# A change to a kernel

A Trainium2 kernel in raw Bass. Each change is traced through the code before it is run; then its result is given, and at the end why.

## The inputs

From the reference program:

~~~python
D_MODEL = 1024
BATCH = 1
SEQ = 512
DEPTH = 2
D_NSA = 512
D_LRU = 512
D_CONV = 512
D_MIX = D_NSA + D_LRU + D_CONV
HEAD_DIM = 64
N_HEADS = D_NSA // HEAD_DIM
N_KV = 2
N_REP = N_HEADS // N_KV
KV_W = N_KV * HEAD_DIM
L_CMP = 32
S_CMP = 16
CMP_HIDDEN = 256
L_SLC = 64
K_SEL = 16
WINDOW = 512
Q_BLOCK = 128
N_BRANCH = 3
ROPE_THETA = 10000.0
LRU_BLOCKS = 8
LRU_BLOCK_W = D_LRU // LRU_BLOCKS
LRU_CONV = 4
LRU_C = 8.0
CONV_K = 31
EPS = 1e-6
NEG = -1e30
FORCE = 1e4
COL_SIZES = (D_NSA, KV_W, KV_W, KV_W, KV_W, KV_W, KV_W, N_HEADS * N_BRANCH,
             D_NSA, D_LRU, D_LRU, D_CONV, D_CONV, D_CONV)
N_IN = D_NSA * 2 + KV_W * 6 + N_HEADS * N_BRANCH + D_LRU * 2 + D_CONV * 3
GRID_W = 64
MEM_LEN = 256
NEG_2 = -1e30
A_HEADS = 8
A_KV_HEADS = 2
B_HEADS = 8
B_KV_HEADS = 2
B_WINDOW = 128
C_HEADS = 8
C_Q_RANK = 256
C_KV_RANK = 128
C_NOPE = 64
C_ROPE = 32
C_V = 64
D_HEADS = 8
D_WIN_R = 8
D_WIN_C = 16
X_HEADS = 4
X_HEAD_DIM = 128
IN_AB = sum(AB_SIZES)
def setup_inputs(seed=0):
    out = dict(first_inputs(seed))
    for name, value in second_inputs(seed + 1).items():
        if name != "x":
            out[name + "_2"] = value
    return out
def setup_inputs(seed=0):
    import zlib
    import numpy as np
    out = dict(_drawn_inputs(seed))
    spreads = {}
    factors = {'norm_g': 3.485,
     'b_gate': 8.0,
     'cmp_pos': 8.0,
     'lru_b_a': 8.0,
     'lru_b_i': 8.0,
     'conv_dw_b': 3.587,
     'conv_ln_g': 6.511,
     'conv_ln_b': 7.163,
     'g_mix_2': 3.475,
     'g_qa_2': 8.0,
     'g_ka_2': 8.0,
     'sink_b_2': 64.0,
     'g_cq_2': 8.0,
     'g_ckv_2': 8.0,
     'rpb_d_2': 6.407,
     'g_xq_2': 7.287,
     'g_mem_2': 4.42}
    for name, (base, spread) in spreads.items():
        noise = np.random.default_rng([zlib.crc32(name.encode()), seed]).standard_normal(out[name].shape)
        drawn = base * np.exp(spread * noise) if base else spread * noise
        out[name] = __import__('jax').numpy.asarray(drawn.astype(out[name].dtype))
    for name, factor in factors.items():
        out[name] = (out[name] * factor).astype(out[name].dtype)
    return out
~~~

## The kernel

This version passes the check below. Parts that the changes do not touch are left out, as marked.

~~~python
from contextlib import ExitStack
import numpy as np
import concourse.bass as bass
from concourse import mybir
F32 = mybir.dt.float32
F32R = mybir.dt.float32r
I32 = mybir.dt.int32
ALU = mybir.AluOpType
ACT = mybir.ActivationFunctionType
AX = mybir.AxisListType
P = 128
T = 512
NT = T // P
D = 1024
DC = D // P
LAYERS = 2
HD = 64
# ... lines 18 to 50 left out
class Strip:
    def __init__(self, part, kind, idx, weight, layer, col, chunks, operand, width=P, cols=T, twice=False, stat=None):
        self.part, self.kind, self.idx, self.weight, self.layer = part, kind, idx, weight, layer
# ... lines 54 to 57 left out
        if kind in HEAD_KINDS:
            first = col - P * idx + HD * idx
# ... lines 60 to 62 left out
        self.at, self.k, self.m, self.w, self.strip = at, k, m, w, strip
        self.whole = strip.whole
        self.pool = not self.whole and not (strip.part[0] in ("XK", "XV") and k)
def plan():
    strips = []
    def add(*a, **k):
        strips.append(Strip(*a, **k))
    for l in range(LAYERS):
        for c in range(4):
            for kind in ("z_lru", "u_lru", "glu_b", "glu_a", "z_conv"):
                add(("A", l), kind, c, "w_in", l, COLS[kind] + P * c, DC, ("h1", l))
        b = [("k_c", 0), ("v_c", 0), ("q", 0), ("c", 0, 0), ("q", 1), ("c", 0, 1), ("q", 2), ("d", 0), ("q", 3), ("c", 1, 0),
             ("k_s", 0), ("c", 1, 1), ("v_s", 0), ("d", 1), ("k_w", 0), ("g", 0), ("v_w", 0),
             ("z_nsa", 0), ("z_nsa", 1), ("z_nsa", 2), ("z_nsa", 3)]
        for kind, *i in b:
# ... lines 78 to 81 left out
            else:
                add(("B", l), kind, i[0], "w_in", l, COLS[kind] + P * i[0], DC, ("h1", l))
        for c in range(4):
            add(("PW", l), "pw2", c, "conv_w_pw2", l, P * c, 4, ("un", l))
        for c in range(DC):
            add(("OUT", l), "resid", c, "w_out", l, P * c, 12, ("mix", l), stat=("h1", l + 1) if l + 1 < LAYERS else ("h2", 0))
    for l in range(LAYERS):
# ... lines 89 to 98 stand in the diff
            for c in range(2):
                add(("DN", 0), "cq", c, "w_in_cd_2", 0, P * c, DC, ("h2", l))
            add(("DN", 0), "ckv", 0, "w_in_cd_2", 0, 256, DC, ("h2", l))
            add(("DN", 0), "krope", 0, "w_in_cd_2", 0, 320, DC, ("h2", l), width=96)
            for half in range(2):
                for kind, col in (("qd", 416), ("kd", 928), ("vd", 1440)):
                    for c in range(2):
                        add(("DN", half), kind, c, "w_in_cd_2", 0, col + P * (2 * half + c), DC, ("h2", l))
            for half in range(2):
                for i in range(4):
                    add(("C", half), "uq", i, "w_uq_2", 0, 96 * (4 * half + i), 2, ("cq",), width=96)
                    add(("C", half), "ukv", i, "w_ukv_2", 0, P * (4 * half + i), 1, ("ckv",))
            for c in range(DC):
                add(("OUT2", l), "resid", c, "w_out_cd_2", 0, P * c, DC, ("mix2", l), stat=("h3", l))
        for c in range(4):
            add(("XK", l), "xk", c, "w_xkv_2", l, P * c, DC, ("mem", l), cols=MEM)
        for c in range(4):
            add(("XV", l), "xv", c, "w_xkv_2", l, 512 + P * c, DC, ("mem", l), cols=MEM)
        for c in range(4):
            add(("XQ", l), "xq", c, "w_xq_2", l, P * c, DC, ("h3", l))
        for c in range(DC):
# ... lines 120 to 128 left out
    at, pieces = 0, []
# ... lines 130 to 166 left out
def build(nc, stream, x_in, mem_in, pos_in, par_in, const_in, extra_in, lruw_in, bias_in, out, counts):
    STRIPS, PIECES, _ = plan()
    new = {}
    first_pass = counts is None
    with ExitStack() as ctx:
# ... lines 172 to 178 left out
        def mark(topic, key=None, by=1):
            seen = new.setdefault(topic, {})
            seen["#"] = seen.get("#", 0) + by
            assert key is None or key not in seen, (topic, key)
            if key is not None:
                seen[key] = seen["#"]
            return sem(topic), by
        def after(topic, key=None):
            if key is None:
                return sem(topic), new[topic]["#"]
            if first_pass:
                return sem(topic), 1
            return sem(topic), counts[topic][key]
# ... lines 192 to 197 left out
        side_hi = sb("side_hi", [P, 11, T], F32R)
        side_lo = sb("side_lo", [P, 11, T], F32R)
# ... lines 200 to 204 left out
        cos_t = sb("cos_t", [P, T])
        sin_t = sb("sin_t", [P, T])
# ... lines 207 to 214 left out
        CONV_W = 4 * (PAD + T)
        conv_area = sb("conv_area", [P, CONV_W + 5 * T])
        u_conv = conv_area[:, 0:CONV_W].rearrange("p (c t) -> p c t", c=4)
        acc = conv_area[:, CONV_W:CONV_W + 4 * T].rearrange("p (c t) -> p c t", c=4)
        TEMP = 11 * T
        temp = sb("temp", [P, TEMP])
        def tmp(i, n=T):
            return temp[:, i * T:i * T + n]
        bank = [ctx.enter_context(nc.psum_tensor(f"bank{i}", [P, T], F32)) for i in range(8)]
        def C(name):
            a, w = CONST_AT[name]
            return consts[:, a:a + w]
# ... lines 227 to 253 left out
        def tiles(part):
            kind = part[0]
            out = []
            def qk(hi, lo, chunk, rows, cols):
                return hi[rows, chunk, cols], lo[rows, chunk, cols]
            if kind == "NSA":
                for j in range(4):
                    for i, br in [(None, 0)] + [(i, br) for i in range(NT) for br in (1, 2)]:
                        for r in range(2):
                            h = j + 4 * r
                            rows = slice(HD * r, HD * r + HD)
                            t = dict(scale=HD ** -0.5, sink=None, size=18, width=HD, y=ybuf[:, j, :], chunks=[j], r=r)
                            if br == 0:
                                qs = [slice(P * b, P * b + P) for b in range(NT)]
                                t.update(q=[qk(side_hi, side_lo, j, rows, q) for q in qs], k=(kc_hi[rows, r, :], kc_lo[rows, r, :]),
                                         nk=NT * CMP_PAD, mask=C("cmp_mask"), pos=r, gate=gates[:, :, 3 * h], cmp=True,
                                         pv=[(vcz[:, b, r, :], q) for b, q in enumerate(qs)])
                            else:
                                qs, nk = slice(P * i, P * i + P), P * (i + 1)
                                t.update(q=qk(side_hi, side_lo, j, rows, qs), k=qk(side_hi, side_lo, 3 + br, rows, slice(0, nk)),
                                         nk=nk, mask=C("causal")[:, 384 - P * i:384 - P * i + nk], pos=2 + 4 * i + 2 * (br - 1) + r,
# ... lines 275 to 280 stand in the diff
                for j in range(len(heads) // 2):
                    for i in range(NT):
                        for r in range(2):
                            h = j + 4 * r if kind in ("A2", "B2") else 2 * j + r
                            qs = slice(P * i, P * i + P)
# ... lines 286 to 293 stand in the diff
                                    a = P * (lo - i + 1)
                                    mask = extra("band")[:, a:a + P * (hi - lo)]
                                    sink = PR("sink", 0, h)
                                    yc = 4 + j
                            elif kind == "C2":
                                rows = slice(0, 96)
                                q = qk(side_hi, side_lo, h, rows, qs)
                                v, kchunk, scale, yc = h, 4 + h, 96 ** -0.5, 2 * half + j
                            else:
                                q = qk(side_hi, side_lo, j, rows, qs)
                                v, kchunk, yc = h, 4 + j, 4 + 2 * half + j
                                mask = bias_t[:, h, 7 - 2 * i:15 - 2 * i, :].rearrange("p a b -> p (a b)")
                            k = qk(side_hi, side_lo, kchunk, rows, ks)
                            nk = ks.stop - ks.start
                            pv = [vz[:, v, ks.start // P + b, :] for b in range(nk // P)]
                            out.append(dict(q=q, k=k, nk=nk, mask=mask, scale=scale, sink=sink, gate=None, pv=pv, cmp=False, r=r,
                                            size=2, pos=r, width=HD, y=ybuf[:, yc, qs], chunks=[yc], qs=slice(0, P), start=True, stop=True))
            else:
                for pair in range(2):
                    for i in range(NT):
                        for r in range(2):
                            h = 2 * pair + r
                            qs = slice(P * i, P * i + P)
# ... lines 317 to 331 left out
        sq, sq_sum = [acc[:, 0, :], acc[:, 1, :]], acc[:, 2, :]
        mem_sq, mem_sq_sum = [tmp(0, MEM), tmp(1, MEM)], tmp(2, MEM)
        u_lru, xc, lr, li, la, gb = tmp(0, T + 3), temp[:, T + 8:2 * T + 8], temp[:, 2 * T + 8:3 * T + 8], \
            temp[:, 3 * T + 8:4 * T + 8], temp[:, 4 * T + 8:5 * T + 8], temp[:, 5 * T + 8:6 * T + 8]
        lruw = temp[:, 6 * T + 8:6 * T + 8 + 8 * P].rearrange("p (c m) -> p c m", c=8)
        raws, raw = [tmp(0), tmp(1), tmp(5), tmp(8)], [tmp(0), tmp(1)]
        rt, rr = tmp(2), tmp(3)
        vraw = [tmp(4), tmp(5)]
# ... lines 340 to 344 left out
        hs, hm, vcb = [tmp(6), tmp(7)], tmp(5), tmp(9)
        krb = tmp(10)
        E = [tmp(i) for i in range(E_RING)]
        PT = [tmp(E_RING + i) for i in range(PT_RING)]
        gbuf = [tmp(0), tmp(1)]
        upb, actf = tmp(2), tmp(3)
        mstd = tmp(5, MEM)
# ... lines 352 to 361 stand in the diff
                return [(C("rot"), "cmp")]
            if s.kind == "uq":
                return [(extra("rotc"), s.idx)]
            if s.kind == "krope":
                return [(extra("rotc"), "krope")]
            return []
        UNITS = []
# ... lines 369 to 373 left out
        PROGRAM = [("tables",)]
        for l in range(LAYERS):
            PROGRAM += [("norm", ("h1", l), "norm_g", l), ("strips", ("A", l)), ("strips", ("B", l)), ("end",),
                        ("attend", ("NSA", l)), ("split", ("mix", l), (7,)), ("strips", ("PW", l))]
            if l == 1:
                PROGRAM += [("tables2", "2d")]
# ... lines 380 to 388 stand in the diff
                    PROGRAM += ([("bias", 1)] if half else []) + [("strips", ("DN", half)), ("end",), ("attend", ("D2", half))]
                for half in range(2):
                    PROGRAM += [("strips", ("C", half)), ("end",)]
                    if half == 1:
                        PROGRAM += [("mem", l)]
                    PROGRAM += [("attend", ("C2", half))]
            PROGRAM += [("split", ("mix2", l), (7,)), ("strips", ("OUT2", l)), ("strips", ("XK", l)), ("strips", ("XV", l)),
                        ("norm", ("h3", l), "g_xq", l), ("strips", ("XQ", l)), ("end",), ("attend", ("X2", l)),
                        ("split", ("mix3", l), (2, 3)), ("strips", ("XO", l)), ("norm", ("h4", l), "g_ffn", l)]
            for half in range(2):
                PROGRAM += [("strips", ("FF", l, half)), ("strips", ("DOWN", l, half))]
                if (l, half) == (0, 0):
                    PROGRAM += [("tables2", "c")]
        PROGRAM += [("final",)]
        FACTOR = {}
        for l in range(LAYERS):
            FACTOR.update({("A", l): ("h1", l), ("AB", 0) if l == 0 else ("DN", 0): ("h2", l), ("XK", l): ("mem", l),
# ... lines 406 to 410 left out
        LAST_USE = {("h2", 0): part_range(STRIPS, ("OUT", 1))[-1], ("h1", 1): part_range(STRIPS, ("OUT", 0))[-1],
                    ("h2", 1): part_range(STRIPS, ("FF", 0, 1))[-1]}
# ... lines 413 to 415 left out
        DEFER = {PROGRAM[i][1] for i in range(len(PROGRAM) - 1) if PROGRAM[i][0] == "strips" and PROGRAM[i + 1][0] == "norm"
                 and PROGRAM[i][1][0] in ("OUT", "XO", "DOWN")}
        BEFORE_ATTENTION = {PROGRAM[i][1] for i in range(len(PROGRAM) - 1) if PROGRAM[i][0] == "strips" and PROGRAM[i + 1][0] == "end"
                            and PROGRAM[i][1][0] != "PW"}
        FOLLOWS = {}
        for i, step in enumerate(PROGRAM):
            if step[0] == "attend":
                FOLLOWS[step[1]] = next(part_range(STRIPS, st[1])[0] for st in PROGRAM[i:] if st[0] == "strips")
        TURNS = [s.n for s in STRIPS if s.kind in ("v_s", "v_w", "v", "vd", "ukv", "xv")]
        for i, n in enumerate(TURNS):
            STRIPS[n].turn = i
        ATT, Y_GROUP, at_tile, at_group = {}, {}, 0, 0
        held = {}
# ... lines 429 to 435 stand in the diff
                    t["bank"] = banks[(at_tile - ts[0]["a"]) % len(banks)]
                    t["held"] = held.get(t["bank"])
                    held[t["bank"]] = at_tile
                    t["first"], t["last"] = t["pos"] == 0, t["pos"] == t["size"] - 1
                    at_tile += 1
                    at_group += t["last"]
                    for c in t["chunks"]:
                        Y_GROUP[family, c] = t["g"]
                ATT[step[1]] = ts
        ENDS = 0
        for i, step in enumerate(PROGRAM):
            if step[0] == "end":
                PROGRAM[i] = ("end", ENDS)
# ... lines 449 to 463 left out
        def mixed_chunk(name, k):
            if name[0] == "mix":
                return (4, 0, 8)[k // 4] + k % 4
            return (k + 4) % 8 if name == ("mix2", 1) else k
        def extras(part):
            ex = {}
            def at(i, *stage):
                ex.setdefault(i, []).append(stage)
            kind = part[0]
            if kind == "NSA":
# ... lines 474 to 477 left out
                for c in range(4):
                    at(14 + c, "ln_centre", l, c)
                    at(37 + c, "ln_scale", l, c)
                    at(72 + c // 2, "ln_silu", l, c)
                    at(74 + c // 2, "ln_split", l, c)
                    at(48 + c, "split", ("mix", l), c)
                at(30, "ln_var", l)
                at(32, "ln_factor", l)
# ... lines 486 to 496 stand in the diff
                at(16, "split", ("mix2", 1), 6)
            elif kind == "X2":
                for k in range(2):
                    at(16 + k, "split", ("mix3", part[1]), k)
            return ex
        LN_MEAN, LN_V, LN_R, LN_T = small[:, 76:80], small[:, 64:68], small[:, 68:72], small[:, 72:76]
        def sums_of(name):
            m, f = name[0] == "mem", name[0] == "first"
            a = 64 + 12 * (m or f)
            n = (MEM if m else T) // P
            if f:
                buf, total = [u_conv[:, 0, PAD:], u_conv[:, 1, PAD:]], u_conv[:, 2, PAD:]
            else:
                buf, total = (mem_sq, mem_sq_sum) if m else (sq, sq_sum)
# ... lines 511 to 518 stand in the diff
                return vraw[s.idx], (2 * s.idx, 2 * s.idx + 1)
# ... lines 520 to 525 stand in the diff
        def head_sums(n):
            k = STRIPS[n].kind
            w = 2 if k in ("qn", "kn") else 1
            a = 88 + 24 * (n % 2)
            return (w, {"cq": 256, "ckv": P}.get(k, HD)) + tuple(small[:, a + 8 * i:a + 8 * i + NT * w] for i in range(3))
        def first_strip(name):
            return next(s.n for s in STRIPS if s.operand == name)
        def ends_norm(s):
            return s.kind in ("qn", "kn", "ckv") or s.kind == "cq" and s.idx == 1
# ... lines 535 to 546 left out
            return small[:, at:at + w], small[:, at + SUMS:at + SUMS + w]
        def pair_rows(t):
            at = T * (t["a"] % E_RING)
            return temp[:, at:at + 2 * T].rearrange("p (r c) -> p r c", r=2)[:, :, 0:NT * CMP_PAD].rearrange("p r (b n) -> p r b n", b=NT)
        def MX(a):
# ... lines 552 to 557 stand in the diff
                return side_hi[:, c, :], side_lo[:, c, :]
            if s.kind == "kd":
                return side_hi[:, 4 + s.idx, :], side_lo[:, 4 + s.idx, :]
            c, a = 4 + s.idx // 2, MEM * (s.idx % 2)
            return side_hi[:, c, a:a + MEM], side_lo[:, c, a:a + MEM]
# ... lines 563 to 601 left out
        def _(pe):
# ... lines 603 to 606 left out
            def factor_sum(name):
# ... lines 608 to 610 left out
                pe.wait_ge(*after("squares_added", (name, DC - 1)))
# ... lines 612 to 627 left out
            def strip(n, fresh, between):
                s = STRIPS[n]
                if n >= 2:
                    pe.wait_ge(*after("strip_taken", n - 2))
# ... lines 632 to 654 left out
            def side(n):
# ... lines 656 to 660 left out
                if s.n in TURNS:
                    src, _ = turn_src(s)
                    pe.wait_ge(*after("strip_taken", n))
# ... lines 664 to 668 left out
                if s.kind == "cmp2" and s.idx == 1:
                    pe.wait_ge(*after("strip_taken", n))
# ... lines 671 to 688 left out
            def rotate(n):
                s = STRIPS[n]
                for u in s.units:
                    rot, _ = UNITS[u]
                    pe.wait_ge(*after("head_normed" if s.kind in ("qn", "kn") else "strip_taken", n))
                    if u >= 1:
                        pe.wait_ge(*after("rope_taken", u - 1))
                    rows = 96 if s.kind in ("uq", "krope") else P
# ... lines 697 to 727 left out
            def attend(part):
# ... lines 729 to 757 left out
                def value(t, b):
# ... lines 759 to 761 left out
                    if t["cmp"]:
                        v, qs = t["pv"][b]
# ... lines 764 to 784 left out
                for i in range(len(ts) + OUT_LAG + 1):
# ... lines 786 to 794 left out
                    for stage in between.get(i, ()):
                        extra_stage(*stage)
            def extra_stage(kind, l, c=None):
                if kind in ("ln_sum", "ln_var"):
                    pe.wait_ge(*after("ln_added" if kind == "ln_sum" else "ln_squares", l))
                    for i in range(NT):
                        ins = pe.matmul(bank[0][:, i:i + 1], u_conv[:, 0, PAD + P * i:PAD + P * i + P], C("ones")[:, 0:1], start=True, stop=True)
                    ins.then_inc(*mark(kind, l))
                elif kind in ("ln_spread", "ln_spread_factor"):
                    pe.wait_ge(*after("ln_mean" if kind == "ln_spread" else "ln_factor", l))
                    f = LN_MEAN if kind == "ln_spread" else LN_R
                    for i in range(NT):
# ... lines 807 to 813 stand in the diff
                pe.wait_ge(*after("part_ended", ("D", k)))
            seen = set()
            for step in PROGRAM:
                kind = step[0]
                if kind == "strips":
                    rng = part_range(STRIPS, step[1])
                    name = FACTOR.get(step[1])
# ... lines 821 to 828 left out
                elif kind == "attend":
                    attend(step[1])
                elif kind == "end":
# ... lines 832 to 836 left out
        def _(act):
# ... lines 838 to 850 left out
            def high(name, k, src, scale=1.0):
                act.activation(operand(name, k)[0], src, ACT.Copy, scale=scale).then_inc(*mark("operand_high", (name, k)))
            def square(name, c, src):
# ... lines 854 to 856 left out
                act.activation(total if c == 0 else buf[c % 2], src, ACT.Square).then_inc(*mark("squares", (name, c)))
            def norm(name, g, l, last):
                if name in LAST_USE:
                    act.wait_ge(*after("weights_used", last_of(LAST_USE[name])))
                for c in range(DC):
# ... lines 862 to 867 left out
                    else:
                        act.wait_ge(*after("strip_taken", SOURCE[name][c]))
# ... lines 870 to 880 left out
            def factor_copy(name):
                _, _, nt, _, _, _, _ = sums_of(name)
                act.wait_ge(*after("factor_spread", name))
                act.activation(mstd if name[0] == "mem" else rstd[:, :], bank[7][:, 0:P * nt], ACT.Copy).then_inc(*mark("factor_in", name))
            def evac(n):
                s = STRIPS[n]
                k = s.kind
                if k in ("z_lru", "z_conv", "z_nsa"):
                    c = s.idx + {"z_nsa": 0, "z_lru": 4, "z_conv": 8}[k]
                    act.wait_ge(*after("strip_taken", n))
                    act.activation(ybuf[:, c, :], ybuf[:, c, :], ACT.Silu).then_inc(*mark("z_silu", n))
                elif k == "glu_b":
                    act.wait_ge(*after("strip_taken", n))
                    act.activation(gb, gb, ACT.Sigmoid).then_inc(*mark("glu_sig", n))
                elif k == "g":
                    act.wait_ge(*after("strip_taken", n))
                    act.activation(gsb, gsb, ACT.Sigmoid, bias=PR("b_gate", s.layer)[0:24, :]).then_inc(*mark("gates_sig", s.layer))
                elif k in ("qn", "kn", "cq", "ckv"):
                    act.wait_ge(*after("strip_taken", n))
# ... lines 900 to 902 left out
                elif k == "cmp1":
                    kv, c = s.idx
                    act.wait_ge(*after("strip_taken", n))
                    act.activation(hid[:, c, :], hid[:, c, :], ACT.Silu).then_inc(*mark("cmp_silu", (s.layer, c)))
                elif k == "pw2":
                    act.wait_ge(*after("strip_taken", n))
                    high(("mix", s.layer), 8 + s.idx, mixed(("mix", s.layer), 8 + s.idx))
                elif k == "resid" and s.stat is not None:
                    act.wait_ge(*after("strip_taken", n))
                    if s.stat == ("h2", 0):
                        x = x_t[:, s.idx, :]
                        square(("first", 0), s.idx, x)
                        act.wait_ge(*after("squares", (("first", 0), s.idx)))
# ... lines 916 to 924 left out
                elif k == "cmp2" and s.idx == 0:
                    act.wait_ge(*after("strip_taken", n))
                    act.activation(kc_hi[:, :, 0:N_CMP], kcr.rearrange("p (g n) -> p g n", g=2), ACT.Copy
                                   ).then_inc(*mark("kc_high", s.layer[0]))
                elif k in ("qd", "kd", "xq", "xk"):
                    act.wait_ge(*after("strip_taken", n))
                    hi, _ = direct(s)
                    act.activation(hi, raw[n % 2][:, 0:s.cols], ACT.Copy).then_inc(*mark("direct_high", n))
                elif k == "ukv":
                    act.wait_ge(*after("strip_taken", n))
                    i = s.idx
                    act.activation(side_hi[0:HD, 4 + i, :], vraw4[0:HD, i, :], ACT.Copy)
                    act.activation(side_hi[HD:96, 4 + i, :], krb[HD:96, :], ACT.Copy).then_inc(*mark("direct_high", n))
                elif k == "gate":
                    act.wait_ge(*after("strip_taken", n))
# ... lines 940 to 960 left out
            def roped(n):
                s = STRIPS[n]
                for u in s.units:
                    dst = UNITS[u][1]
                    if isinstance(dst, int):
                        rows = 96 if s.kind == "uq" else P
                        act.wait_ge(*after("roped", u))
                        act.activation(side_hi[0:rows, dst, :], rr[0:rows, :], ACT.Copy).then_inc(*mark("roped_high", u))
# ... lines 969 to 981 left out
            def attend(part):
# ... lines 983 to 1027 left out
            def split(name, k):
# ... lines 1029 to 1034 left out
            def sines():
                act.wait_ge(*after("angles", 0))
                act.activation(sin_t[:, :], ybuf[:, 2, :], ACT.Sin).then_inc(*mark("sines", 0))
                act.activation(cos_t[:, :], ybuf[:, 3, :], ACT.Sin).then_inc(*mark("sines", 1))
# ... lines 1039 to 1043 left out
            for at, step in enumerate(PROGRAM):
# ... lines 1045 to 1049 left out
                elif kind == "norm":
# ... lines 1051 to 1053 left out
                    norm(step[1], step[2], l, PROGRAM[at - 1][1] if PROGRAM[at - 1][0] == "strips" else None)
                elif kind == "tables2":
                    name = step[1]
                    act.wait_ge(*after("tables2_free", name))
                    if name == "2d":
# ... lines 1059 to 1065 stand in the diff
                    act.wait_ge(*after("bias_free", step[1]))
                    load_bias(step[1])
                elif kind == "mem":
                    l = step[1]
                    act.dma_start(mem_t, mem_in.rearrange("(c p) t -> p c t", p=P)).then_inc(*mark("mem_in", l, 16))
                elif kind == "strips":
                    rng = part_range(STRIPS, step[1])
                    most = last_of(rng[-1]) if step[1] in BEFORE_ATTENTION else len(PIECES)
                    for n in rng:
                        split_to(min(last_of(n + 1), most))
                        if n == rng[0] and step[1] in FACTOR:
# ... lines 1077 to 1079 left out
                            if step[1] == ("DN", 0):
# ... lines 1081 to 1101 left out
        def _(dve):
            state = {"split": 0}
            def settle(ins):
                ins.then_inc(*mark("dve_step"))
                dve.wait_ge(*after("dve_step"))
# ... lines 1107 to 1132 left out
            def norm(name, g, l, last):
# ... lines 1134 to 1142 left out
            def factor(name):
                _, _, nt, at, v, r, t = sums_of(name)
                r1 = sums_of(("first", 0))[5]
                if name == ("h2", 0):
                    factor(("first", 0))
                    dve.wait_ge(*after("factor", ("first", 0)))
# ... lines 1149 to 1165 left out
            def scaled(n, dst, rows=P, factor=None):
                s = STRIPS[n]
                f = rstd if factor is None else factor
                return dve.tensor_tensor(dst, bank[n % 2][0:rows, 0:s.cols], f[0:rows, 0:s.cols], ALU.mult)
            def evac(n):
# ... lines 1171 to 1173 left out
                src = bank[n % 2]
                if k in ("z_lru", "z_conv", "z_nsa"):
                    c = s.idx + {"z_nsa": 0, "z_lru": 4, "z_conv": 8}[k]
                    scaled(n, ybuf[:, c, :]).then_inc(*mark("strip_taken", n))
                elif k == "u_lru":
                    l, c = s.layer, s.idx
                    scaled(n, u_lru[:, LRU_K - 1:]).then_inc(*mark("strip_taken", n))
                    dve.wait_ge(*after("strip_taken", n))
# ... lines 1182 to 1188 left out
                elif k == "glu_b":
                    scaled(n, gb).then_inc(*mark("strip_taken", n))
                elif k == "glu_a":
                    l, c = s.layer, s.idx
                    u = u_conv[:, c, PAD:]
                    scaled(n, u).then_inc(*mark("strip_taken", n))
                    dve.wait_ge(*after("strip_taken", n))
                    dve.wait_ge(*after("glu_sig", n - 1))
                    dve.tensor_tensor(u, u, gb, ALU.mult).then_inc(*mark("glu", (l, c)))
# ... lines 1198 to 1204 stand in the diff
                    scaled(n, turn_src(s)[0]).then_inc(*mark("strip_taken", n))
                elif k == "v_c":
                    scaled(n, vcb).then_inc(*mark("strip_taken", n))
                elif k == "g":
                    scaled(n, gsb, 24).then_inc(*mark("strip_taken", n))
                elif k in ("qn", "kn", "cq", "ckv"):
                    scaled(n, HN(n)).then_inc(*mark("strip_taken", n))
                elif k == "cmp1":
                    dve.tensor_copy(hid[:, s.idx[1], :], src[:, 0:62]).then_inc(*mark("strip_taken", n))
                elif k == "cmp2":
                    l = s.layer[0]
                    if s.idx == 0:
                        dve.tensor_copy(kcr, src[:, 0:62]).then_inc(*mark("strip_taken", n))
# ... lines 1218 to 1224 left out
                    else:
                        dve.tensor_copy(vcr, src[:, 0:62]).then_inc(*mark("strip_taken", n))
                elif k == "pw2":
                    c = 8 + s.idx
                    dve.tensor_tensor(ybuf[:, c, :], src[:, :], ybuf[:, c, :], ALU.mult).then_inc(*mark("strip_taken", n))
                elif k == "resid":
                    dve.tensor_tensor(x_t[:, s.idx, :], src[:, :], x_t[:, s.idx, :], ALU.add).then_inc(*mark("strip_taken", n))
                elif k in ("qd", "kd", "xq", "xk"):
                    f = mstd if k == "xk" else None
                    scaled(n, raw[n % 2][:, 0:s.cols], P, f).then_inc(*mark("strip_taken", n))
# ... lines 1235 to 1237 left out
                elif k == "xv":
                    scaled(n, XV(s.idx), P, mstd).then_inc(*mark("strip_taken", n))
                elif k == "ukv":
                    i = s.idx
                    dve.tensor_copy(vraw4[:, i, :], src[:, :]).then_inc(*mark("strip_taken", n))
# ... lines 1243 to 1245 left out
                elif k == "gate":
                    scaled(n, gbuf[s.idx % 2]).then_inc(*mark("strip_taken", n))
                elif k == "up":
                    scaled(n, upb).then_inc(*mark("strip_taken", n))
                    dve.wait_ge(*after("strip_taken", n))
# ... lines 1251 to 1282 left out
            def side(n):
# ... lines 1284 to 1300 left out
                if n in TURNS:
                    i, heads = s.turn, turn_src(s)[1]
                    dve.wait_ge(*after("v_turned", i))
                    src = bank[4 + i % 2]
                    if heads is None:
                        ins = dve.tensor_copy(vx[:, s.idx, :, :].rearrange("p a b -> p (a b)"), src[:, 0:MEM])
                    else:
                        src = src[:, :].rearrange("p (b d) -> p b d", b=NT)
                        for r, v in enumerate(heads):
                            if v is not None:
                                ins = dve.tensor_copy(vz[:, v, :, :], src[:, :, HD * r:HD * r + HD])
# ... lines 1312 to 1322 left out
                if s.kind == "g":
                    l = s.layer
                    dve.wait_ge(*after("gates_turned", l))
                    settle(dve.tensor_copy(gates[:, :, :].rearrange("p i g -> p (i g)"), bank[6][:, 0:NT * 24]))
                    g0 = gates[:, 0, :].rearrange("p (h b) -> p h b", b=3)[:, :, 0]
                    dve.tensor_scalar(g0, g0, C("cmp_any"), None, ALU.mult)
            def rope(n):
                s = STRIPS[n]
# ... lines 1331 to 1346 stand in the diff
                    if isinstance(dst, int):
                        dve.wait_ge(*after("roped_high", u))
                        settle(dve.tensor_tensor(side_lo[0:rows, dst, :], rr[0:rows, :], side_hi[0:rows, dst, :].bitcast(F32), ALU.subtract))
                    elif dst == "cmp":
                        cmp_blocks(s.layer, 0)
            def later(n):
                if STRIPS[n].kind in ("qn", "kn"):
# ... lines 1354 to 1371 left out
            def cmp_blocks(l, kv):
# ... lines 1373 to 1376 left out
                for g in range(2):
                    for odd in range(2):
                        rows = slice(HD * g, HD * g + HD)
                        src = (rr, vcb)[kv][rows, :].rearrange("p (n k a) -> p k a n", k=8, a=2)
# ... lines 1381 to 1385 left out
            def attend(part):
                ts, between = ATT[part], extras(part)
                def maxed(t):
# ... lines 1389 to 1393 left out
                    if t["cmp"]:
                        dve.tensor_tensor(e, x, t["mask"], ALU.add).then_inc(*mark("maxed", a))
                        if t["r"] == 1:
                            dve.wait_ge(*after("maxed", a))
                            first = t | {"a": a - 1}
                            rows, tops = pair_rows(first), pair_sums(first)[1].rearrange("p (r b) -> p r b", r=2)
# ... lines 1400 to 1412 left out
                def normed(pair):
# ... lines 1414 to 1420 left out
                    if t["cmp"]:
                        rows, parts = pair_rows(t), total.rearrange("p (r b) -> p r b", r=2)
# ... lines 1423 to 1463 left out
            def extra_stage(kind, l, c=None):
# ... lines 1465 to 1469 left out
                elif kind == "ln_centre":
                    dve.wait_ge(*after("ln_spread", l))
                    dve.tensor_tensor(acc[:, c, :], acc[:, c, :], bank[0][:, :], ALU.subtract).then_inc(*mark("ln_centred", (l, c)))
# ... lines 1473 to 1481 left out
                elif kind == "ln_scale":
                    dve.wait_ge(*after("ln_spread_factor", l))
                    dve.tensor_tensor(acc[:, c, :], acc[:, c, :], bank[0][:, :], ALU.mult).then_inc(*mark("ln_scaled", (l, c)))
# ... lines 1485 to 1599 left out
        def _(pool):
            def settle(ins):
                ins.then_inc(*mark("pool_step"))
                pool.wait_ge(*after("pool_step"))
# ... lines 1604 to 1613 left out
            def layer_norm(l):
                pool.wait_ge(*after("conv_taps", l))
                s = [u_conv[:, c, PAD:] for c in range(4)]
                pool.tensor_tensor(s[0], acc[:, 0, :], acc[:, 1, :], ALU.add).then_inc(*mark("ln_pool"))
                pool.tensor_tensor(s[1], acc[:, 2, :], acc[:, 3, :], ALU.add).then_inc(*mark("ln_pool"))
                pool.wait_ge(*after("ln_pool"))
                pool.tensor_tensor(s[0], s[0], s[1], ALU.add).then_inc(*mark("ln_added", l))
                for c in range(4):
                    pool.wait_ge(*after("ln_centred", (l, c)))
                    pool.tensor_tensor(s[c], acc[:, c, :], acc[:, c, :], ALU.mult).then_inc(*mark("ln_pool"))
# ... lines 1624 to 1639 left out
def shape_constants():
    f = np.float32
    d = np.arange(P)
    rot = np.zeros((P, P), f)
# ... lines 1644 to 1648 left out
    named = dict(
        ident=np.eye(P, dtype=f), ones=np.ones((P, P), f), halves=(d[:, None] // HD == d[None, :] // HD).astype(f),
        rot=rot,
# ... lines 1652 to 1674 left out
def pack_weights(a):
    strips, pieces, size = plan()
# ... lines 1677 to 1701 left out
        at, w = PARAM_AT[(name, l)]
        out[:v.shape[0], at:at + w] = v
    for l in range(LAYERS):
        for name, src in (("norm_g", "norm_g"), ("lru_conv_b", "lru_conv_b"), ("lru_b_a", "lru_b_a"), ("lru_b_i", "lru_b_i"),
                          ("dw_b", "conv_dw_b"), ("ln_g", "conv_ln_g"), ("ln_b", "conv_ln_b"), ("g_mix", "g_mix_2"),
                          ("g_xq", "g_xq_2"), ("g_mem", "g_mem_2"), ("g_ffn", "g_ffn_2"), ("lru_lam", "lru_lam")):
# ... lines 1708 to 1759 left out
~~~

## The check

Each version is built for the chip and then run in the instruction-level simulator with its race detector on. The run must end, and the outputs must be finite and agree with the reference within bounds. A version can fail by a data race, a semaphore race, a deadlock, NaN or inf, wrong values, a read of memory that it has not written, or a refusal by the build. The simulator fills memory that was never written with NaN and refuses most reads of bytes that still belong to an earlier tile.

## Change 1, to the kernel above

~~~diff
--- before.py
+++ after.py
@@ -89,10 +89,11 @@
         if l == 0:
             for m in range(2):
                 base = 768 * m
-                add(("AB", m), "kn" if m == 0 else "kr", 0, "w_in_ab_2", 0, base + 512, DC, ("h2", l))
+                add(("AB", 0), "kn" if m == 0 else "kr", 0, "w_in_ab_2", 0, base + 512, DC, ("h2", l))
                 for c in range(4):
-                    add(("AB", m), "qn" if m == 0 else "qr", c, "w_in_ab_2", 0, base + P * c, DC, ("h2", l))
-                add(("AB", m), "v", 0, "w_in_ab_2", 0, base + 640, DC, ("h2", l))
+                    add(("AB", 0), "qn" if m == 0 else "qr", c, "w_in_ab_2", 0, base + P * c, DC, ("h2", l))
+            for m in range(2):
+                add(("AB", 0), "v", m, "w_in_ab_2", 0, 768 * m + 640, DC, ("h2", l))
             for c in range(DC):
                 add(("OUT2", l), "resid", c, "w_out_ab_2", 0, P * c, DC, ("mix2", l), stat=("h3", l))
         else:
@@ -275,6 +276,8 @@
                                          gate=gates[:, i, 3 * h + br:3 * h + br + 1], cmp=False, qs=qs, start=False, stop=i == NT - 1 and br == 2,
                                          pv=[vz[:, 2 * (br - 1) + r, b, :] for b in range(i + 1)])
                             out.append(t)
+            elif kind == "AB2":
+                out = tiles(("A2", 0)) + tiles(("B2", 0))
             elif kind in ("A2", "B2", "C2", "D2"):
                 half = part[1]
                 heads = range(8) if kind in ("A2", "B2") else range(4)
@@ -286,8 +289,9 @@
                             rows = slice(HD * r, HD * r + HD)
                             ks, mask, sink, scale, yc = slice(0, T), None, None, HD ** -0.5, j
                             if kind in ("A2", "B2"):
-                                q = qk(side_hi, side_lo, j, rows, qs)
-                                v, kchunk = r, 4
+                                first = 0 if kind == "A2" else 5
+                                q = qk(side_hi, side_lo, first + j, rows, qs)
+                                v, kchunk = r + (0 if kind == "A2" else 2), first + 4
                                 if kind == "B2":
                                     lo, hi = max(0, i - 1), min(NT, i + 2)
                                     ks = slice(P * lo, P * hi)
@@ -352,10 +356,12 @@
         def col(i):
             return small[:, i:i + 1]
         def rope_units(s):
-            if s.kind in ("q", "qn", "qr"):
+            if s.kind in ("q", "qn"):
                 return [(C("rot"), s.idx)]
-            if s.kind in ("k_s", "kn", "kr"):
+            if s.kind in ("k_s", "kn"):
                 return [(C("rot"), 4)]
+            if s.kind in ("qr", "kr"):
+                return [(C("rot"), 5 + s.idx if s.kind == "qr" else 9)]
             if s.kind == "k_w":
                 return [(C("rot"), 5)]
             if s.kind == "k_c":
@@ -380,9 +386,8 @@
             PROGRAM += [("strips", ("OUT", l))]
         for l in range(LAYERS):
             if l == 0:
-                PROGRAM += [("norm", ("h2", l), "g_mix", l), ("strips", ("AB", 0)), ("end",), ("mem", l),
-                            ("tables2", "1d"), ("attend", ("A2", 0)), ("strips", ("AB", 1)), ("end",),
-                            ("attend", ("B2", 0))]
+                PROGRAM += [("norm", ("h2", l), "g_mix", l), ("tables2", "1d"), ("strips", ("AB", 0)), ("end",), ("mem", l),
+                            ("attend", ("AB2", 0))]
             else:
                 PROGRAM += [("norm", ("h2", l), "g_mix", l)]
                 for half in range(2):
@@ -429,7 +434,7 @@
         for step in PROGRAM:
             if step[0] == "attend":
                 ts = tiles(step[1])
-                family = {"NSA": ("mix", step[1][1]), "X2": ("mix3", step[1][1]), "A2": ("mix2", 0), "B2": ("mix2", 0)}.get(step[1][0], ("mix2", 1))
+                family = {"NSA": ("mix", step[1][1]), "X2": ("mix3", step[1][1]), "AB2": ("mix2", 0)}.get(step[1][0], ("mix2", 1))
                 for t in ts:
                     t["a"], t["g"] = at_tile, at_group
                     banks = SCORES if step[1][0] == "NSA" and at_tile - ts[0]["a"] < LN_TILES else SCORES + (0,)
@@ -486,11 +491,9 @@
                 at(35, "ln_spread_factor", l)
                 for j in range(3):
                     at(18 * (j + 1) + 9, "split", ("mix", l), 4 + j)
-            elif kind == "B2":
-                for k in range(4):
-                    at(4 + k, "split", ("mix2", 0), k)
-                for j in range(3):
-                    at(8 * (j + 1) + 8, "split", ("mix2", 0), 4 + j)
+            elif kind == "AB2":
+                for k in range(7):
+                    at(8 * (k + 1) + 8, "split", ("mix2", 0), k)
             elif part == ("C2", 1):
                 for k in range(6):
                     at(2 + k, "split", ("mix2", 1), k)
@@ -511,8 +514,10 @@
             return (buf, total, n, 4 * (m or f),
                     small[:, a:a + n], small[:, a + 4:a + 4 + n], small[:, a + 8:a + 8 + n])
         def turn_src(s):
-            if s.kind == "v_s" or s.kind == "v":
+            if s.kind == "v_s" or s.kind == "v" and s.idx == 0:
                 return vraw[0], (0, 1)
+            if s.kind == "v":
+                return tmp(9), (2, 3)
             if s.kind == "v_w":
                 return vraw[1], (2, 3)
             if s.kind == "vd":
@@ -520,6 +525,8 @@
             if s.kind == "ukv":
                 return vraw4[:, s.idx, :], (None, s.idx)
             return XV(s.idx), None
+        def RAW(n):
+            return raws[n % 4] if STRIPS[n].part[0] == "AB" else raw[n % 2]
         def HN(n):
             s = STRIPS[n]
             return raws[n % 4] if s.kind in ("qn", "kn") else LAT(s.kind, s.idx)
@@ -552,6 +559,8 @@
             return col(40 + a % E_RING)
         def score_bank(t):
             return bank[t["bank"]][:, 0:t["nk"]]
+        def tables_of(s):
+            return (acc[:, 0, :], acc[:, 1, :]) if s.kind in ("qr", "kr") else (cos_t, sin_t)
         def direct(s):
             if s.kind in ("qd", "xq"):
                 c = s.idx
@@ -807,7 +816,7 @@
                         ins = pe.matmul(bank[0][:, P * i:P * i + P], f[:, i:i + 1].to_broadcast([P, P]), ident, start=True, stop=True)
                     ins.then_inc(*mark(kind, l))
             def rope_src(s):
-                return raws[s.n % 4] if s.kind in ("qn", "kn") else raw[s.n % 2]
+                return RAW(s.n)
             def pe_end(k):
                 pe.drain().then_inc(*mark("part_ended_pe", ("P", k)))
                 pe.wait_ge(*after("part_ended_act", ("A", k)))
@@ -1059,7 +1068,7 @@
                         for e in ("rotc", "band", "colmask"):
                             a, w = EXTRA_AT[e]
                             act.dma_start(extra(e), extra_in[:, a:a + w]).then_inc(*mark("extra_in", e, 16))
-                    for e, t in (("cos", cos_t), ("sin", sin_t)):
+                    for e, t in (("cos", acc[:, 0, :]), ("sin", acc[:, 1, :])) if name == "1d" else (("cos", cos_t), ("sin", sin_t)):
                         a, w = EXTRA_AT[e + name]
                         act.dma_start(t[:, :], extra_in[:, a:a + w]).then_inc(*mark("tables_in", (e, name), 16))
                 elif kind == "bias":
@@ -1198,7 +1207,7 @@
                     dve.wait_ge(*after("glu", (l, c)))
                 elif k in ("q", "k_s", "k_w", "k_c", "qr", "kr", "krope"):
                     rows = 96 if k == "krope" else P
-                    scaled(n, raw[n % 2][0:rows, :], rows).then_inc(*mark("strip_taken", n))
+                    scaled(n, RAW(n)[0:rows, :], rows).then_inc(*mark("strip_taken", n))
                 elif k == "uq":
                     dve.tensor_copy(raw[n % 2][0:96, :], src[0:96, :]).then_inc(*mark("strip_taken", n))
                 elif k in ("v_s", "v_w", "v", "vd"):
@@ -1331,16 +1340,17 @@
                 for u in s.units:
                     dst = UNITS[u][1]
                     rows = 96 if s.kind in ("uq", "krope") else P
-                    src = raws[n % 4] if s.kind in ("qn", "kn") else raw[n % 2]
+                    src = RAW(n)
                     dve.wait_ge(*after("rotated", u))
-                    table = {("AB", 0): "2d", ("AB", 1): "1d", ("DN", 0): "c"}.get(s.part)
+                    table = {"qn": "2d", "kn": "2d", "qr": "1d", "kr": "1d", "krope": "c"}.get(s.kind)
+                    cos, sin = tables_of(s)
                     if table is not None:
                         dve.wait_ge(*after("tables_in", ("sin", table)))
                         if table == "2d":
                             dve.wait_ge(*after("extra_in", "colmask"))
-                    settle(dve.tensor_tensor(rt[0:rows, :], bank[3][0:rows, :], sin_t[0:rows, :], ALU.mult))
+                    settle(dve.tensor_tensor(rt[0:rows, :], bank[3][0:rows, :], sin[0:rows, :], ALU.mult))
                     to = rr if dst != "krope" else krb
-                    dve.tensor_tensor(to[0:rows, :], src[0:rows, :], cos_t[0:rows, :], ALU.mult).then_inc(*mark("rope_taken", u))
+                    dve.tensor_tensor(to[0:rows, :], src[0:rows, :], cos[0:rows, :], ALU.mult).then_inc(*mark("rope_taken", u))
                     dve.wait_ge(*after("rope_taken", u))
                     dve.tensor_tensor(to[0:rows, :], to[0:rows, :], rt[0:rows, :], ALU.add).then_inc(*mark("roped", u))
                     dve.wait_ge(*after("roped", u))
~~~

### Trace

1. The hunks, in order.
 - plan(): all twelve AB strips join part ("AB",0): kn, qn0-3, kr, qr0-3, v0, v1.
 - tiles(): "AB2" is A2 then B2. B2 uses side chunks 5-9 and vz 2-3.
 - rope_units: qr and kr go to side chunks 5-8 and 9.
 - PROGRAM: ("tables2","1d") moves to directly after norm h2, ahead of the strips. One attend replaces two.
 - Family and extras: the family map is renamed, and splits 0-6 fall at tiles 16 to 64.
 - turn_src: v1 goes through tmp(9) to heads (2, 3).
 - RAW: AB strips use raws[n % 4].
 - tables_of: qr and kr read acc[:,0] and acc[:,1], and the 1d DMAs now write there.
 - DVE rope: the awaited table follows the kind; sin/cos come from tables_of.

2. Are the new side chunks and heads in bounds? side_hi is `[P, 11, T]` and the highest chunk is 9. B2 reads q from 5+j and k from 9, matching the writers `5 + s.idx` and 9. The v index r+2 gives 2 and 3; NSA already reaches `2 * (br - 1) + r` = 3. Writers and readers agree.

3. Do the splits come after their chunks are complete? A2 has 4 j × 4 i × 2 r = 32 tiles, eight per chunk, and B2 has the same. Chunk k ends at tile 8k+7, and its split is at 8k+16, so chunk 0 splits at 16, chunk 3 at 40 and chunk 6 at 64. The PE loop `range(len(ts) + OUT_LAG + 1)` reaches 64. Chunk 7 keeps its split step `("split", ("mix2", l), (7,))`. This is the same spacing that B2 had for its own chunks.

4. Do the temporary slots overlap? raws are tmp(0), tmp(1), tmp(5), tmp(8); rt and rr are tmp(2), tmp(3); v0 uses tmp(4) and v1 tmp(9). tmp(9) is vcb only for v_c, in the first layers. TEMP is 11*T, so tmp(9) exists. The scores take temp only in attention, after ("end",). These are distinct slots.

5. Does the shared rope path keep its unit order? rotate(n) has `pe.wait_ge(*after("rope_taken", u - 1))`. kr follows qn3 directly, and qn waits on "head_normed" while kr waits on "strip_taken". DVE has a separate `later(n)` for qn and kn. If kr's rotation were issued before qn3's, PE and DVE would wait on each other. The loop calling side and later is left out, so the lag cannot be determined; this remains open.

6. Who used acc[:,0] and acc[:,1] before the 1d DMA? `sq` is exactly those two and sq_sum is acc[:,2]. ACT writes the last h2 squares of OUT(1), c=6 and c=7, there, and an adder marks "squares_added". The 1d DMA now follows norm h2 on ACT, guarded by `act.wait_ge(*after("tables2_free", name))`. The place that marks tables2_free, and the adder's code, are left out. Whether the last additions are covered is not visible. The later h3 squares wait for strip_taken of OUT2, which DVE issues after the ropes and the end barrier, so that side is ordered.

7. Now the semaphore of the table DMAs. All use topic tables_in: `act.dma_start(t[:, :], ...).then_inc(*mark("tables_in", (e, name), 16))`. ACT's order is cos 2d to 16, sin 2d to 32, cos 1d to 48, sin 1d to 64. The 2d pair is issued in `PROGRAM += [("tables2", "2d")]`, before strips OUT(1). DVE's only printed wait for it is in rope: `dve.wait_ge(*after("tables_in", ("sin", table)))`, value 32.

8. Did the earlier code keep the 1d increments out of that wait? There the 1d step came after strips ("AB",0) and its end. By then DVE had passed the wait for 32 in the kn and qn ropes, so the count was 32 when the 1d DMAs were issued. After the change ACT issues both 1d DMAs before the AB strips, whereas the first wait for 32 comes at kn's rope, inside those strips. All four DMAs may be outstanding together.

9. Can the wait of 32 then be met by other increments? The Trainium skill's DMA page says that each participating engine posts its own increment, that two in-flight DMAs sharing a semaphore can fill one another's count, and that one queue does not order completion. A DMA using all 16 engines gives sixteen increments of 1. For example 15 from cos 2d, 15 from sin 2d and 2 from cos 1d make 32 while some 2d rows are missing. DVE would then read cos_t or sin_t unfinished.

10. Does another line close this? The extra wait `after("extra_in", "colmask")` covers a different DMA and says nothing about the tables. On ACT the printed line before the 1d issue is the tables2_free wait. It would close the question only if its hidden marker had already waited for 2d arrival; no printed line does so, as the ropes, the only printed readers of these tables, come later. For kr and qr the wait is 64, the total of all four, and is sound. The "c" pair comes after FF(0,0), long after 64.

11. Are operands and cos/sin choices legal? acc slices are F32 in SBUF, as cos_t was. qn and kn still read cos_t with the 2d tables, krope is awaited as "c", and uq takes no table wait, as before since part ("C", …) was not in the map. FACTOR names ("AB", 0) only.

12. Weighing. The moved 1d load lets its increments meet the wait for 32 intended for the 2d tables, on a semaphore that was ordered before; this follows from printed lines, apart from the hidden tables2_free marker. The acc/squares overlap and the rope order rest on hidden lines and rank below it. The forecast is a semaphore race on tables_in.

Verdict before the run: it fails with a semaphore race (chance of passing: 30 in 100).

### Result

The version failed with a semaphore race.

~~~text
SemaphoreRace: DVE (I-21926) waits for semaphore $163 s_tables_in >= 32, which can be met by Activation (I-16499) (incremented it to 16), Activation (I-16500) (incremented it to 32) and also by Activation (I-16643) (incremented it to 48), Activation (I-16644) (incremented it to 64): on hardware the wait may pass after either.
~~~

## Trying a fix

Steps 7 to 9 found this fault. DVE (I-21926) is the 2d wait for 32 on s_tables_in; I-16499 and I-16500 are the counted 2d increments, and I-16643 and I-16644 are the 1d ones, to 48 and 64. The repair is to order the 1d issue after both 2d arrivals.

~~~diff
--- before.py
+++ after.py
@@ -1065,4 +1065,6 @@
                     name = step[1]
                     act.wait_ge(*after("tables2_free", name))
+                    if name == "1d":
+                        act.wait_ge(*after("tables_in", ("sin", "2d")))
                     if name == "2d":
                         for e in ("rotc", "band", "colmask"):
~~~

ACT now waits for all 32 increments of the 2d pair before it issues either 1d DMA, so the 1d increments follow the ones that DVE counts. No new deadlock is expected, since both 2d DMAs were issued earlier by ACT itself; no semaphore or space is added. The remaining risk is a hidden fault: the last squares in acc against the 1d load, or the order of kr's rotation after qn3's. Chance of passing: 77 in 100.

The patched version deadlocked.

~~~text
DeadlockException: Deadlock detected!
simulate(): machine quiescent with 23 timeline(s) still parked — deadlock:
  core 0 I-16730: parked on SemWait { wait: SyncWait { sync_type: semaphore, id: 185, ant_name: Some("s_roped"), wait_mode: sem_ge_imm, wait_value: Some(18), wait_reg: None }, receive_overhead_ns: 8 }
  core 0 I-16732: parked on DeviceAcquire { device: Engine { engine: Activation, component: WAIT_STAGE }, role: OTHER, parts: DeviceParts { mask: 65535, mode: 0 } }
  core 0 I-16734: parked on DeviceAcquire { device: Engine { engine: Activation, component: WAIT_STAGE }, role: OTHER, parts: DeviceParts { mask: 65535, mode: 0 } }
  core 0 I-22010: parked on SemWait { wait: SyncWait { sync_type: semaphore, id: 123, ant_name: Some("s_rotated"), wait_mode: sem_ge_imm, wait_value: Some(18), wait_reg: None }, receive_overhead_ns: 11 }
[cut]
~~~

### A second try, on top of the first

The semaphore race is gone; the deadlock it hid now shows, the order left open in step 5. ACT (I-16730) waits for s_roped 18 and I-22010, likely DVE's rope, for s_rotated 18; PE's line is likely in the cut. Two layers give 14 units (q0-3, k_c, k_s, k_w), so kn is unit 14, qn0-3 are 15 to 18 and kr is 19. Seventeen rotations are done, up to qn1. An eighteenth that is qn2's would need only unit 16 taken. Likely kr's comes first, because normed heads lag by more strips; it waits for "rope_taken" of unit 18, qn3, while DVE waits for kr's rotation. Change 1 set kr directly after qn3. With the wait in `rotate` kept, a repair must keep unit order on every engine. Moving both v strips between them does so, without touching the wait that guards bank[3].

~~~diff
--- before.py
+++ after.py
@@ -93,6 +93,7 @@
                 for c in range(4):
                     add(("AB", 0), "qn" if m == 0 else "qr", c, "w_in_ab_2", 0, base + P * c, DC, ("h2", l))
-            for m in range(2):
-                add(("AB", 0), "v", m, "w_in_ab_2", 0, 768 * m + 640, DC, ("h2", l))
+                if m == 0:
+                    for i in range(2):
+                        add(("AB", 0), "v", i, "w_in_ab_2", 0, 768 * i + 640, DC, ("h2", l))
             for c in range(DC):
                 add(("OUT2", l), "resid", c, "w_out_ab_2", 0, P * c, DC, ("mix2", l), stat=("h3", l))
~~~

In the stall kr, two strips behind qn2, came before it, but after qn1, three behind. With v0 and v1 between, kr stands three behind qn3, the distance at which the order held, so qn3 should go first. Each raws slot is still reused four strips later, tmp(4) and tmp(9) stay separate, and the weights follow the same plan(). Left-out lags and a race between the squares and the 1d load in acc remain the risks. Chance of passing: 70 in 100.

The patched version passed the check.

The run confirms that no race or deadlock is left in the simulator; the patched version was not run on a chip. Both patches cure, and all 1d work stays in the one AB part; only the flight of the 2d and 1d loads together is given up. "would need only unit 16 taken" is false: qn2 also waits for "head_normed". "Each raws slot is still reused four strips later" is false: the slots of qn0 and qn1 wait eight. The rotation lags were guessed from the stall.

## Why change 1 failed

Two rules decide the case. The first is in the message and in the Trainium skill's DMA page: engines finish independently, and two in-flight DMAs sharing a semaphore can fill each other's count. An increment that a wait does not count is safe if it is ordered after that wait, or after the increments that the wait counted. In the passing kernel the 1d step stood after the `("AB", 0)` strips and their `("end",)`, behind the kn and qn ropes. On a chip DVE could read unfinished `cos_t` or `sin_t` if the loads are still outstanding together (not run).

The second rule belongs to the deadlock: an engine that issues in order must not reach a wait whose producer needs something that this engine issues later. `rotate` waits for the unit before it, so strips with different lags must still rotate in unit order. Before the change, kn and the qn strips stood in a part without kr, and that part's v strip, an `("end",)` and the A2 attention came between qn3 and kr.

The trace in hindsight. The forecast was right, and by the real cause. Steps 7 to 9 decided it: the values 16, 32, 48, 64 and the wait for 32 match the message, and the sum 15 + 15 + 2 = 32 holds. Step 10 left the hidden marker of `tables2_free` open; the report shows that it does not order the 1d increments behind the wait. Step 5 had named the order of the kr and qn3 rotations as open. It was a second fault, which showed as a deadlock once the race was gone; step 12 ranked it below the race. Step 6 (the squares in acc) rested on left-out lines; the patched version keeps the 1d load into acc and passed, which clears that overlap for the checker only.

To carry over. When a DMA load is moved earlier, check every wait on its semaphore for a lower count: if neither that wait need have passed nor the loads that it counts have landed before the moved DMA is issued, the new increments can meet it. The moved group then needs its own semaphore, or must be issued after that wait or after the earlier group has landed, or the wait must be for the total of both groups. When parts are merged, check too that strips with different lags still meet their shared waits in order.
